# A change to a kernel

A Trainium2 kernel in raw Bass. Each change is traced through the code before it is run; then its result is given, and at the end why.

## The inputs

From the reference program:

~~~python
D_MODEL = 1024
BATCH = 1
SEQ = 256
DEPTH = 2
N_EVEN = (DEPTH + 1) // 2
N_ODD = DEPTH // 2
D_A = D_MODEL // 2
A_CONV = 3
D_B = D_MODEL // 2
POOL_WINDOWS = (2, 4, 8, 16)
POOL_GROUPS = len(POOL_WINDOWS)
POOL_GC = D_B // POOL_GROUPS
EV_IN = 3 * D_A + D_B
EV_MIX = D_A + D_B
D_C = D_MODEL // 2
HEAD_DIM = 64
H_C = D_C // HEAD_DIM
Q_BLOCK = 128
D_D = D_MODEL // 2
D_CONV = 31
OD_IN = 3 * D_C + H_C + 2 * D_D
OD_MIX = D_C + D_D
D_FF = int(math.ceil((8 * D_MODEL / 3) / 256) * 256)
ALPHA = (2.0 * DEPTH) ** 0.25
BETA = (8.0 * DEPTH) ** -0.25
LN_EPS = 1e-5
ATTN_HEADS = 8
ATTN_WIDTH = ATTN_HEADS * HEAD_DIM
GLA_HEADS = 4
GLA_DK = 64
GLA_DV = 128
GLA_K_WIDTH = GLA_HEADS * GLA_DK
GLA_V_WIDTH = GLA_HEADS * GLA_DV
GLA_GATE_RANK = 16
GLA_TAU = 16.0
GLA_CHUNK = 64
MIX_WIDTH = ATTN_WIDTH + GLA_V_WIDTH
IN_WIDTH = 3 * ATTN_WIDTH + 2 * GLA_K_WIDTH + 2 * GLA_V_WIDTH + GLA_GATE_RANK
D_FF_2 = -(-8 * D_MODEL // (3 * 256)) * 256
ROPE_THETA = 500000.0
def setup_inputs(seed=0):
    out = dict(first_inputs(seed))
    for name, value in second_inputs(seed + 1).items():
        if name != "x":
            out[name + "_2"] = value
    return out
def setup_inputs(seed=0):
    import zlib
    import numpy as np
    out = dict(_drawn_inputs(seed))
    spreads = {}
    factors = {'od_cn_b': 3.993}
    for name, (base, spread) in spreads.items():
        noise = np.random.default_rng([zlib.crc32(name.encode()), seed]).standard_normal(out[name].shape)
        drawn = base * np.exp(spread * noise) if base else spread * noise
        out[name] = __import__('jax').numpy.asarray(drawn.astype(out[name].dtype))
    for name, factor in factors.items():
        out[name] = (out[name] * factor).astype(out[name].dtype)
    return out
~~~

## The kernel

This version passes the check below. Parts that the changes do not touch are left out, as marked.

~~~python
from contextlib import ExitStack
import concourse.bass as bass
from concourse import mybir
ALU = mybir.AluOpType
ACT = mybir.ActivationFunctionType
AX_X = mybir.AxisListType.X
F32 = mybir.dt.float32
F32R = mybir.dt.float32r
I32 = mybir.dt.int32
P = 128
D = 1024
SEQ = 256
NT = SEQ // P
KD = D // P
CH = 512
# ... lines 16 to 18 left out
KF = D_FF // P
HALF = D // 2
DEPTH = 2
ALPHA = (2.0 * DEPTH) ** 0.25
LN_EPS = 1e-5
RMS_EPS = 1e-6
HEADS = 8
HD = 64
# ... lines 27 to 32 stand in the diff
GLA_H = 4
GLA_DK = 64
GLA_DV = 128
GLA_SCALE = GLA_DK ** -0.5
GLA_TAU = 16.0
DILATED = ((128, 1), (512, 4), (2048, 16))
WINDOWS = (2, 4, 8, 16)
PAD = 16
LAYERS = ("even", "odd", "hyb", "hyb")
# ... lines 42 to 47 left out
GATES = 8
TINY = {1: (0, GATES), 2: (GATES, RANK), 3: (GATES + RANK, RANK)}
TINY_W = GATES + 2 * RANK
LEVELS = (128, 64, 32, 16, 8, 4, 2, 1)
C_IDENT = 0
C_ONE = C_IDENT + P
C_CAUSAL = C_ONE + 1
C_DIL = C_CAUSAL + P
C_COS = C_DIL + 3 * P
# ... lines 57 to 63 stand in the diff
PARAMS = 16 * 7
N_RAW = 4
N_W = 12
LOOP = 3
def shape_constants():
    import numpy as np
# ... lines 70 to 83 left out
    for t in range(NT):
        c[:, C_COS + ROPE_HALF * t:C_COS + ROPE_HALF * (t + 1)] = np.cos(ang[P * t:P * (t + 1)])
        c[:, C_SIN + ROPE_HALF * t:C_SIN + ROPE_HALF * (t + 1)] = np.sin(ang[P * t:P * (t + 1)])
    for n, m in enumerate(LEVELS[1:]):
        blk = i // (2 * m)
        right = i // m % 2
        c[:, C_LEVEL + P * n:C_LEVEL + P * (n + 1)] = (
# ... lines 91 to 97 stand in the diff
    def at(self, layer, i):
        return self.layers.index(layer) * self.per + i + 1
class Chain:
    def __init__(self, eng, sem):
        self.eng, self.sem, self.n = eng, sem, 0
    def step(self, ins):
        self.n += 1
        ins.then_inc(self.sem, 1)
        return self.n
# ... lines 107 to 116 left out
def blocks_kernel(nc, a, out):
    ctx = ExitStack()
    with ctx:
        top = [1280]
        def place(name, shape, dt, at=None):
            size = 4
            for n in shape[1:]:
                size *= n
            if at is None:
                at = top[0]
                top[0] += (size + 31) // 32 * 32
            return nc.alloc_sbuf_tensor_at(name, list(shape), dt, offset=at), at
        raw, _ = place("raw", [P, N_RAW, 2 * CH], F32)
        w_hi, _ = place("w_hi", [P, N_W, 2 * CH], F32R)
        w_lo, _ = place("w_lo", [P, N_W, 2 * CH], F32R)
        x, _ = place("x", [P, NT, D], F32)
        a_hi, at_a = place("a_hi", [P, KD, SEQ], F32R)
        a_lo, _ = place("a_lo", [P, KD, SEQ], F32R)
        h_hi, at_h = place("h_hi", [P, KF, SEQ], F32R)
        h_lo, at_hl = place("h_lo", [P, KF, SEQ], F32R)
        rows, at_rows = place("rows", [P, 3, D], F32)
        nbuf, _ = place("nbuf", [P, D], F32)
        const, _ = place("const", [P, N_CONST], F32)
        pcol, _ = place("pcol", [P, 4, N_ROWS], F32)
        w_up, _ = place("w_up", [2 * RANK, 2, SEQ], F32)
        tiny_hi, _ = place("tiny_hi", [P, KD, GATES], F32R)
# ... lines 143 to 148 stand in the diff
        assert top[0] <= nc.SBUF_PARTITION_SIZE_BYTES, top[0]
        tiny_raw, _ = place("tiny_raw", [P, KD, TINY_W], F32, at_s)
        prow, _ = place("prow", [N_ROWS, HALF], F32, at_s + 4096)
        squares, _ = place("squares", [P, D], F32, at_s)
        Y_LO = KF - KD
        at_m = at_h + KD * SEQ * 4
        def scratch(name, shape, slot):
            return place(name, shape, F32, int(at_m + 4096 * slot))[0]
# ... lines 157 to 159 left out
        qT, _ = place("qT", [P, 4, SEQ], F32, at_hl + Y_LO * SEQ * 4)
        kT, _ = place("kT", [P, 4, SEQ], F32, at_h)
        p_v = scratch("p_v", [P, NT, CH], 2)
        y_tok = scratch("y_tok", [P, NT, CH], 6)
        N_PROBS = 4
        probs = late("probs", [P, N_PROBS, 3 * P], 0)
        probsT = late("probsT", [P, 2, 3 * P], 6144)
        o_bias, _ = place("o_bias", [P, HEADS, 3 * P], F32, at_rows + 4 * D)
# ... lines 168 to 176 left out
        e_pool = scratch("e_pool", [P, 4, SEQ], 5.75)
        e_y = scratch("e_y", [P, 4, SEQ], 0)
        e_u, _ = place("e_u", [P, 4, PAD + SEQ], F32, at_h)
        e_sA, _ = place("e_sA", [P, 4, PAD + SEQ], F32, at_hl + Y_LO * SEQ * 4)
        e_edge, _ = place("e_edge", [P, 4, PAD], F32, at_hl + (Y_LO + 5) * SEQ * 4)
# ... lines 182 to 194 stand in the diff
        g_qkT = scratch("g_qkT", [P, 4, SEQ], 3)
        g_v = scratch("g_v", [P, NT, CH], 4)
        g_r = scratch("g_r", [P, NT, CH], 5)
        g_o = scratch("g_o", [P, NT, CH], 0)
        g_z, _ = place("g_z", [P, 2, SEQ], F32, at_s)
        g_e, _ = place("g_e", [P, 2, SEQ], F32, at_s + 2048)
        g_b, _ = place("g_b", [P, 2, SEQ], F32, at_s + 4096)
        g_lowT, _ = place("g_lowT", [2 * RANK, SEQ], F32, at_s + 6400)
        g_x = scratch("g_x", [P, 2, 2, SEQ], 6)
        g_att, _ = place("g_att", [P, 2 * GLA_H, P], F32, at_h + 4 * SEQ * 4)
        g_far, _ = place("g_far", [P, GLA_H, P], F32, at_hl + (Y_LO + 4) * SEQ * 4)
        ident = const[:, C_IDENT:C_IDENT + P]
# ... lines 207 to 223 left out
        ps = ctx.enter_context(nc.psum_tensor("ps", [P, 8, CH], F32))
        acc, tb = ps[:, 0:4, :], ps[:, 4:8, :]
        IN_BANK = ((0, 2), (1, 3))
# ... lines 227 to 249 left out
        def sem(name):
            return ctx.enter_context(nc.semaphore(name))
# ... lines 252 to 254 left out
        def stage(name, per, layers=None):
            return Stage(sem(name), per, every if layers is None else layers)
        raw_in = [sem(f"raw_in{i}") for i in range(N_RAW)]
        x_in = [[sem(f"x_in{t}_{h}") for h in range(2)] for t in range(NT)]
        const_in, prow_in, params_in, rows_in, out_done = sem("const_in"), sem("prow_in"), sem("params_in"), sem("rows_in"), sem("out_done")
# ... lines 260 to 272 left out
        scaled2 = stage("scaled2", NT, [k for k in bounds if pre[k]])
        x_sum = stage("x_sum", NT, [k for k in bounds if pre[k]])
        x_ready = stage("x_ready", NT, bounds)
        act_step, dve_step, pool_step = sem("act_step"), sem("dve_step"), sem("pool_step")
        set_up, tiny_high, params_turned, params_out = sem("set_up"), sem("tiny_high"), sem("params_turned"), sem("params_out")
# ... lines 278 to 289 stand in the diff
        qk_turned, q_out, k_out = stage("qk_turned", 4, attn), stage("q_out", 2, attn), stage("k_out", 2, attn)
        logits, lows, weighed = stage("logits", HEADS, attn), stage("lows", HEADS, attn), stage("weighed", HEADS, attn)
        p_turned, attended = stage("p_turned", HEADS, attn), stage("attended", HEADS, attn)
        p_even, p_odd_a, p_odd_v = stage("p_even", HEADS // 2, attn), stage("p_odd_a", HEADS // 2, [1]), stage("p_odd_v", HEADS // 2, hyb)
        shared = stage("shared", NT, attn)
# ... lines 295 to 336 left out
        def tile_done(eng, t, l, phase, c=0):
            if t == 0:
                eng.wait_ge(acc_done, acc_at(l, phase, c))
            else:
                last = {"A": U_A[l] + 3, "B": U_B[l] + KD - 1, "C": U_C[l] + 3, "D": U_D[l] + KF - 1}[phase]
                eng.wait_ge(w_used, c * 4 + (last + 1) if phase in "AC" else last + 1)
# ... lines 343 to 410 left out
        def _(pe):
# ... lines 412 to 489 left out
            def turn_x(kk, t):
# ... lines 491 to 495 left out
                for h in range(2):
# ... lines 497 to 501 left out
                    tr.then_inc(x_turned.sem, 1)
            def turn_blocks(bank, src, col, st):
                for b in range(2):
                    for t in range(NT):
                        tr = nc.tensor.transpose(tb[:, bank, SEQ * b + P * t:SEQ * b + P * (t + 1)],
                                                 src[:, t, col + P * b:col + P * (b + 1)], ident)
                tr.then_inc(st.sem, 1)
            def turn_tile(bank, src, st):
                for b in range(4):
                    tr = nc.tensor.transpose(ps[:, bank, P * b:P * (b + 1)], src[:, P * b:P * (b + 1)], ident)
                tr.then_inc(st.sem, 1)
            def tiny(l, bank, st):
# ... lines 514 to 521 left out
                mm.then_inc(st.sem, 1)
            def low_rank(l, bank, st):
# ... lines 524 to 529 left out
                mm.then_inc(st.sem, 1)
            def even_hook(c, q):
                if (c, q) == (1, 3):
# ... lines 533 to 536 left out
                    tr.then_inc(params_turned, 1)
# ... lines 538 to 549 left out
            def even_rest():
# ... lines 551 to 553 left out
                for i in range(2):
                    for g in range(2 * i, 2 * i + 2):
                        mm = nc.tensor.matmul(tb[:, i, SEQ * (g % 2):SEQ * (g % 2 + 1)], w_grp[:, g, :], e_pool[:, g, :],
                                              start=True, stop=True)
                    mm.then_inc(e_turned.sem, 1)
# ... lines 559 to 569 left out
                out_units(0, range(1, KD), 1)
            def odd_hook(c, q):
                if (c, q) == (0, 2):
# ... lines 573 to 580 stand in the diff
                    turn_qk(1, 0)
                if (c, q) == (4, 1):
                    pe.wait_ge(a_out, out_at(1, 3, 1))
# ... lines 584 to 600 stand in the diff
                pe.wait_ge(shared.sem, shared.at(1, 1))
                out_units(1, range(3), 1)
                for t in range(NT):
# ... lines 604 to 610 left out
            def hyb_hook(l):
                def hook(c, q):
                    if (c, q) == (0, 2):
                        low_rank(l, 0, l_sum)
                    if (c, q) == (1, 1):
                        pe.wait_ge(l_out.sem, l_out.at(l, 0))
                        for b in range(2):
                            mm = nc.tensor.matmul(tb[:, 2, SEQ * b:SEQ * (b + 1)], w_up[:, l - 2, P * b:P * (b + 1)], g_lowT[:, :],
                                                  start=True, stop=True)
                        mm.then_inc(z_done.sem, 1)
# ... lines 621 to 634 left out
            def level(l, n):
# ... lines 636 to 652 left out
                mm.then_inc(g_pair.sem, 1)
# ... lines 654 to 667 left out
            def linear_values(l):
                pe.wait_ge(g_kept.sem, g_kept.at(l, NL))
                pe.wait_ge(a_out, out_at(l, NA[l] - 1, 1))
                for t in range(NT):
                    for h in range(GLA_H):
# ... lines 673 to 675 left out
                        mm = nc.tensor.matmul(acc[:, 1 + 2 * t, cols], g_att[:, kept_at(h, t), :], g_v[:, t, cols],
                                              start=(t == 0), stop=True)
                    mm.then_inc(g_done.sem, 1)
# ... lines 679 to 691 left out
            def head_turn(l, h):
# ... lines 693 to 695 left out
                for i in range(3):
                    tr = nc.tensor.transpose(tb[:, 2 + h % 2, P * i:P * (i + 1)], probs[:, h % N_PROBS, P * i:P * (i + 1)], ident)
                tr.then_inc(p_turned.sem, 1)
            def head_values(l, h):
                pe.wait_ge(p_out(l, h).sem, p_out(l, h).at(l, h // 2))
                cols = slice(HD * h, HD * (h + 1))
                pT = probsT[:, h % 2, :]
                nc.tensor.matmul(acc[:, 0, cols], pT[:, 0:P], p_v[:, 0, cols], start=True, stop=True)
# ... lines 704 to 714 stand in the diff
                if LAYERS[l] == "hyb":
                    pe.wait_ge(g_kept.sem, g_kept.at(l, NL))
                odd = LAYERS[l] == "odd"
# ... lines 718 to 724 stand in the diff
                head_turn(l, 0)
                head_turn(l, 1)
# ... lines 727 to 733 stand in the diff
                    head_values(l, 2 * j + 1)
                    if not odd and j == 2:
                        turn_y(l, g_normed, 0)
# ... lines 737 to 744 stand in the diff
                    pe.wait_ge(ready.sem, ready.at(l, t))
                    turn_tile(y_part(l, first + t)[2], src[:, t, :], y_turned)
            def turn_ffn(l, c, buf):
# ... lines 748 to 750 left out
                for b in range(2):
                    for t in range(NT):
                        tr = nc.tensor.transpose(tb[:, 0, SEQ * b + P * t:SEQ * b + P * (t + 1)],
                                                 glu[:, buf, t, P * b:P * (b + 1)], ident)
                tr.then_inc(h_turned.sem, 1)
# ... lines 756 to 786 left out
        def _(act):
            chain = Chain(act, act_step)
            fed = [0]
            def high(v):
# ... lines 791 to 793 left out
                nc.scalar.activation(w_hi[:, v.slot, :], raw[:, v.raw, :], ACT.Copy).then_inc(w_high, 1)
# ... lines 795 to 798 left out
            def x_split(kk, t, halves=(0, 1)):
                for h in halves:
                    act.wait_ge(x_turned.sem, x_turned.at(kk, 2 * t + h))
                    nc.scalar.activation(a_hi[:, 4 * h:4 * h + 4, P * t:P * (t + 1)],
                                         tb[:, h, :].rearrange("p (b n) -> p b n", b=4), ACT.Copy).then_inc(x_high.sem, 1)
# ... lines 804 to 843 left out
            def chunk_out(l, c, t):
# ... lines 845 to 854 left out
                nc.scalar.activation(dst, bank, f).then_inc(a_out, 1)
            def blocks(bank):
                return tb[:, bank, :].rearrange("p (b n) -> p b n", b=2)
            def even_step(c):
                if c == 1:
                    act.wait_ge(params_turned, 1)
                    nc.scalar.activation(pcol[:, :, :], tb[:, 3, 0:4 * N_ROWS].rearrange("p (b r) -> p b r", b=4),
                                         ACT.Copy).then_inc(params_out, 1)
                    act.wait_ge(e_turned.sem, e_turned.at(0, 1))
                    for i in range(2):
                        nc.scalar.activation(e_cT[:, 2 * i:2 * i + 2, :], blocks(i), ACT.Copy).then_inc(e_act.sem, 1)
                if c == 2:
                    for i in range(2):
                        act.wait_ge(e_turned.sem, e_turned.at(0, 4 + i))
                        nc.scalar.activation(e_u[:, 2 * i:2 * i + 2, PAD:], blocks(i), ACT.Copy).then_inc(e_act.sem, 1)
            def even_rest():
                for g in range(4):
                    act.wait_ge(e_turned.sem, e_turned.at(0, 6 + g // 2))
                    nc.scalar.activation(h_hi[:, 4 + g, :], tb[:, g // 2, SEQ * (g % 2):SEQ * (g % 2 + 1)], ACT.Copy,
                                         scale=pcol[:, g, R_PSCALE:R_PSCALE + 1]).then_inc(e_high.sem, 1)
                for i in range(2):
                    act.wait_ge(e_dve.sem, e_dve.at(0, 2 + i))
                    nc.scalar.activation(h_hi[:, 2 * i:2 * i + 2, :], e_y[:, 2 * i:2 * i + 2, :], ACT.Copy).then_inc(e_high.sem, 1)
# ... lines 878 to 880 left out
                nc.scalar.activation(low_w[:, :, :, 0, :], tiny_raw[:, :, GATES:].rearrange("p k (l r) -> p k l r", l=2),
                                     ACT.Copy).then_inc(tiny_high, 1)
            def odd_step(c, end):
                if c == 1:
                    act.wait_ge(o_fsum.sem, o_fsum.at(1, 0))
# ... lines 886 to 894 stand in the diff
                if c == 3:
                    q_part(1)
                feed(end)
# ... lines 898 to 904 stand in the diff
                act.wait_ge(ready.sem, ready.at(l, 0))
                chain.step(nc.scalar.activation(z_abs, z, ACT.Abs))
                chain.settle()
                chain.step(nc.scalar.activation(e, z_abs, ACT.Exp, scale=-1.0))
                chain.settle()
                nc.scalar.activation(soft, e, ACT.Ln, bias=1.0).then_inc(done.sem, 1)
            def odd_rest():
# ... lines 912 to 920 stand in the diff
                    for b in range(4):
                        ins = nc.scalar.activation(o_y[:, t, b, :], tb[:, t, P * b:P * (b + 1)], ACT.Silu,
                                                   scale=pcol[:, b, R_CNG:R_CNG + 1], bias=pcol[:, b, R_CNB:R_CNB + 1])
                        if b < 3:
                            chain.step(ins)
                    ins.then_inc(o_silu.sem, 1)
                    chain.settle()
                    act.wait_ge(o_silu.sem, o_silu.at(1, t))
                    nc.scalar.activation(h_hi[:, 4:8, P * t:P * (t + 1)], o_y[:, t, :, :], ACT.Copy).then_inc(y_high.sem, 1)
                feed(U_C[1] + 4)
            def hyb_step(l, c, end):
                if c == 0:
                    act.wait_ge(l_sum.sem, l_sum.at(l, 0))
                    nc.scalar.activation(g_lowT[:, :], tb[0:2 * RANK, 0, 0:SEQ], ACT.Copy).then_inc(l_out.sem, 1)
                    feed(end)
                    act.wait_ge(z_done.sem, z_done.at(l, 0))
                    for b in range(2):
                        col = 2 * (l - 2) + b
                        ins = nc.scalar.activation(g_z[:, b, :], tb[:, 2, SEQ * b:SEQ * (b + 1)], ACT.Identity,
                                                   bias=pcol[:, col, R_GLAB:R_GLAB + 1])
                        if b == 0:
                            chain.step(ins)
                    ins.then_inc(z_out.sem, 1)
                    chain.settle()
                    log_sigmoid_part(g_z[:, :, :], g_e[:, :, :], g_b[:, :, :], g_e[:, :, :], z_out, z_log, l)
                if c == 1:
                    for i in range(2):
                        act.wait_ge(gqk_turned.sem, gqk_turned.at(l, 1))
                        nc.scalar.activation(g_qkT[:, 2 * i:2 * i + 2, :], blocks(i), ACT.Copy,
                                             scale=GLA_SCALE if i == 0 else 1.0).then_inc(gqk_out.sem, 1)
# ... lines 951 to 956 left out
            def level_decay(l, n):
# ... lines 958 to 960 left out
                nc.scalar.activation(g_e[:, :, :], g_z[:, :, :], ACT.Exp, scale=1.0 / GLA_TAU).then_inc(g_exp.sem, 1)
# ... lines 962 to 970 left out
            def linear_squares(l):
                for t in range(NT):
                    act.wait_ge(g_done.sem, g_done.at(l, t))
                    for h in range(GLA_H):
                        ins = nc.scalar.activation(nbuf[:, CH * t + P * h:CH * t + P * (h + 1)],
                                                   acc[:, 1 + 2 * t, GLA_DV * h:GLA_DV * (h + 1)], ACT.Square,
                                                   accum_out=g_ssq[:, t, h:h + 1])
                ins.then_inc(g_spread.sem, 1)
            def q_part(l):
# ... lines 980 to 991 stand in the diff
                    nc.scalar.activation(kT[:, 2 * i:2 * i + 2, :], blocks(2 + i), ACT.Copy).then_inc(k_out.sem, 1)
            def turned_weights(l, h):
# ... lines 994 to 996 left out
                nc.scalar.activation(probsT[:, h % 2, :], tb[:, 2 + h % 2, 0:3 * P], ACT.Copy).then_inc(p_out(l, h).sem, 1)
            def weights(l, h):
                at = h % N_PROBS
                act.wait_ge(lows.sem, lows.at(l, h))
                for t, part in enumerate((slice(0, P), slice(P, 3 * P))):
                    ins = nc.scalar.activation(probs[:, at, part], probs[:, at, part], ACT.Exp, scale=-1.0,
                                               bias=low_of[:, at, t:t + 1], accum_out=total[:, t, h:h + 1])
                ins.then_inc(weighed.sem, 1)
            def attention(l):
                odd = LAYERS[l] == "odd"
                for j in range(HEADS // 2):
# ... lines 1008 to 1014 stand in the diff
                        split_y(l, (0,))
                    turned_weights(l, 2 * j)
                    if odd:
                        turned_weights(l, 2 * j + 1)
                if not odd:
                    split_y(l, (1,))
            def split_y(l, which):
                for i in which:
                    b, t, bank = y_part(l, i)
                    act.wait_ge(y_turned.sem, y_turned.at(l, i))
                    nc.scalar.activation(h_hi[:, b:b + 4, P * t:P * (t + 1)],
                                         ps[:, bank, :].rearrange("p (b n) -> p b n", b=4), ACT.Copy).then_inc(y_high.sem, 1)
# ... lines 1027 to 1031 left out
            def ffn_split(l, c):
                act.wait_ge(h_turned.sem, c + h_turned.at(l, 0))
                dst = h_hi[:, :, :].rearrange("p (c b) n -> p c b n", b=2)[:, c, :, :]
                nc.scalar.activation(dst, blocks(0), ACT.Copy).then_inc(h_high.sem, 1)
            params = [(prow[row:row + src.shape[0], :], src, prow_in) for row, src in (
                (R_EVCONV, a["ev_conv_w"][0]), (R_PSCALE, a["ev_pool_scale"]), (R_DW, a["od_dw_w"][0]), (R_DWB, a["od_dw_b"]),
                (R_CNG, a["od_cn_g"]), (R_CNB, a["od_cn_b"]), (R_GLAB, a["gla_b_gate_2"].rearrange("(o l) n -> o (l n)", o=1)))]
            params.append((const[:, P:N_CONST], a["shape_consts"][:, P:N_CONST], const_in))
            params.append((w_grp[:, :, :], a["ev_pool_w"][0].rearrange("g c d -> c g d"), params_in))
# ... lines 1041 to 1046 stand in the diff
            def load_params(n):
                for dst, src, landed in params[:n]:
                    act.dma_start(dst, src).then_inc(landed, 16)
                del params[:n]
# ... lines 1051 to 1113 left out
        def _(dve):
# ... lines 1115 to 1130 left out
            def boundary(k, t, units=0):
# ... lines 1132 to 1174 left out
                else:
# ... lines 1176 to 1183 left out
                    V.tensor_scalar(nbuf[:, :], nbuf[:, :], rstd2[:, t:t + 1], None, ALU.mult).then_inc(x_ready.sem, 1)
# ... lines 1185 to 1193 left out
            def blocks(bank):
                return tb[:, bank, :].rearrange("p (b n) -> p b n", b=2)
            def even_step(c):
                if c == 1:
                    for i in range(2):
                        dve.wait_ge(e_act.sem, e_act.at(0, i))
                        dve.wait_ge(e_turned.sem, e_turned.at(0, 3))
                        V.tensor_tensor(e_m[:, 2 * i:2 * i + 2, :], blocks(2 + i), e_cT[:, 2 * i:2 * i + 2, :], ALU.mult).then_inc(e_dve.sem, 1)
# ... lines 1202 to 1211 left out
                if c == 2:
# ... lines 1213 to 1225 left out
                    dve.wait_ge(const_in, 16 * 2)
# ... lines 1227 to 1233 left out
                    V.tensor_tensor(e_pool[:, :, 0:PAD], e_edge[:, :, :], e_u[:, :, PAD:2 * PAD], ALU.subtract).then_inc(e_pooled.sem, 1)
            def even_rest():
                for g in range(4):
                    dve.wait_ge(e_high.sem, e_high.at(0, 1 + 2 * (g // 2)))
                    V.scalar_tensor_tensor(h_lo[:, Y_LO + 4 + g, :], tb[:, g // 2, SEQ * (g % 2):SEQ * (g % 2 + 1)],
                                           pcol[:, g, R_PSCALE:R_PSCALE + 1], h_hi[:, 4 + g, :].bitcast(F32),
                                           ALU.mult, ALU.subtract).then_inc(e_low.sem, 1)
                feed(U_B[0] + 4)
                for i in range(2):
                    dve.wait_ge(e_turned.sem, e_turned.at(0, 8 + i))
                    V.tensor_tensor(e_y[:, 2 * i:2 * i + 2, :], blocks(2 + i), e_y[:, 2 * i:2 * i + 2, :], ALU.mult).then_inc(e_dve.sem, 1)
                for i in range(2):
                    dve.wait_ge(e_high.sem, e_high.at(0, 4 + i))
                    V.tensor_tensor(h_lo[:, Y_LO + 2 * i:Y_LO + 2 * i + 2, :], e_y[:, 2 * i:2 * i + 2, :],
                                    h_hi[:, 2 * i:2 * i + 2, :].bitcast(F32), ALU.subtract).then_inc(e_low.sem, 1)
                feed(U_C[0])
                dve.wait_ge(tiny_high, 1)
# ... lines 1251 to 1289 stand in the diff
                if c == 3:
                    feed(end)
                    convolve(7)
                if c == 4:
                    feed(end)
                    dve.wait_ge(const_in, 16 * 2)
                    dve.wait_ge(cum_spread, 16)
                    causal = const[:, C_CAUSAL:C_CAUSAL + P].unsqueeze(1).broadcast_to([P, HEADS, P])
                    chain.step(V.tensor_tensor(o_bias[:, :, 0:P], o_bias[:, :, P:2 * P], causal, ALU.add))
# ... lines 1299 to 1305 stand in the diff
                convolve(len(taps))
                for t in range(NT):
                    dve.wait_ge(o_back.sem, o_back.at(1, t))
                    chain.step(V.bn_stats(c_bn[:, t, :], tb[:, 2 + t, :]))
                    chain.settle()
                    V.bn_aggr(c_mv[:, t, :], c_bn[:, t, :]).then_inc(o_spread.sem, 1)
                for t in range(NT):
                    dve.wait_ge(o_scaled.sem, o_scaled.at(1, t))
                    dve.wait_ge(o_spread.sem, o_spread.at(1, t))
                    V.tensor_scalar(o_z[:, t, :], tb[:, 2 + t, :], c_mv[:, t, 0:1], c_rstd[:, t:t + 1], ALU.subtract,
                                    ALU.mult).then_inc(o_normed.sem, 1)
# ... lines 1317 to 1322 left out
            def rope(l):
# ... lines 1324 to 1334 left out
                V.tensor_tensor(x2, prod[:, 2], prod[:, 3], ALU.add).then_inc(roped.sem, 1)
# ... lines 1336 to 1433 left out
            def attention(l, beside):
                tile_done(dve, 1, l, "A", NA[l] - 1)
                for j in range(HEADS // 2):
                    head_lows(l, 2 * j)
                    head_lows(l, 2 * j + 1)
                    if LAYERS[l] == "hyb" and j:
                        turned_weights(l, 2 * j - 1)
                    beside(j)
                if LAYERS[l] == "hyb":
                    split_y(l, (0,))
                    turned_weights(l, HEADS - 1)
                    split_y(l, (1,))
# ... lines 1446 to 1566 left out
def kernel(**inputs):
    import concourse.bacc as bacc
    import numpy as np
    from concourse.bass_utils import run_bass_kernel_spmd
# ... lines 1571 to 1576 stand in the diff
    result = run_bass_kernel_spmd(nc, [arrays], core_ids=[0])
    return result.results[0]["out"]
~~~

## The check

Each version is built for the chip and then run in the instruction-level simulator with its race detector on. The run must end, and the outputs must be finite and agree with the reference within bounds. A version can fail by a data race, a semaphore race, a deadlock, NaN or inf, wrong values, a read of memory that it has not written, or a refusal by the build. The simulator fills memory that was never written with NaN and refuses most reads of bytes that still belong to an earlier tile. The race detector takes semaphore waits and drains, with what follows from them, as order. Queue order serves between TensorE's matmuls and transposes, except in the row-tile case below; on another engine it does not order a compute instruction's write after an earlier compute instruction's read, whatever the distance. It also counts as data races, when nothing orders them, two engines on one PSUM bank and 32-partition quadrant, reads included; two matmuls from different row tiles of one tiling mode into one bank and quadrant; and two Pool instructions in which different Q7 cores both read or both write the same 16 partitions, the cores being counted from each operand's start partition. A wait on an engine's compute instruction covers its earlier compute instructions. Most reads of SBUF or PSUM bytes last written under another tensor's name are refused, padding included.

## Change 1, to the kernel above

~~~diff
--- before.py
+++ after.py
@@ -27,6 +27,7 @@
 SCALE = HD ** -0.5
 MASKED = -1e30
 TAPS = 31
+QUADS = 8
 ROPE_HALF = 8
 ROPE_THETA = 500000.0
 RANK = 16
@@ -57,7 +58,8 @@
 C_SIN = C_COS + NT * ROPE_HALF
 C_LEVEL = C_SIN + NT * ROPE_HALF
 C_POOL = C_LEVEL + (len(LEVELS) - 1) * P
-N_CONST = C_POOL + len(WINDOWS) * PAD
+C_EYE = C_POOL + len(WINDOWS) * PAD
+N_CONST = C_EYE + 32
 R_EVCONV, R_PSCALE, R_DW, R_DWB, R_CNG, R_CNB, R_GLAB = 0, 3, 4, 35, 36, 37, 38
 N_ROWS = 39
 PROW = 16 * 7
@@ -91,7 +93,14 @@
             (blk[:, None] == blk[None, :]) & (right[:, None] == 0) & (right[None, :] == 1))
     for g, w in enumerate(WINDOWS):
         c[:, C_POOL + PAD * g:C_POOL + PAD * (g + 1)] = 1.0 / np.minimum(np.arange(PAD) + 1, w)
+    c[:, C_EYE:C_EYE + 32] = np.tile(np.eye(32), (4, 1))
     return c
+def tap_quads(taps):
+    import numpy as np
+    quads = np.zeros((4 * QUADS, HALF), np.float32)
+    quads[:TAPS] = taps
+    quads = quads.reshape(QUADS, 4, 4, 4, 32).transpose(1, 4, 2, 0, 3)
+    return np.ascontiguousarray(quads.reshape(P, 4, 4 * QUADS)[:, 2:].reshape(P, 2 * 4 * QUADS))
 class Stage:
     def __init__(self, sem, per, layers):
         self.sem, self.per, self.layers = sem, per, layers
@@ -143,6 +152,7 @@
         tiny_lo, _ = place("tiny_lo", [P, KD, GATES], F32R)
         low_w, _ = place("low_w", [P, KD, 2, 2, RANK], F32R)
         fbias, _ = place("fbias", [GATES, 1], F32)
+        quads, _ = place("quads", [P, 2, QUADS, 4], F32)
         stat, _ = place("stat", [P, 160], F32)
         silu, at_s = place("silu", [P, 2, NT, FC], F32)
         glu, _ = place("glu", [P, 2, NT, FC], F32)
@@ -182,13 +192,17 @@
         PADT = TAPS - 1
         o_d1 = scratch("o_d1", [P, NT, CH], 3)
         o_d2 = scratch("o_d2", [P, NT, CH], 4)
-        o_pad = scratch("o_pad", [P, 4, PADT + SEQ], 3)
-        o_acc = scratch("o_acc", [P, 4, SEQ], 5)
+        XW = SEQ + 4 * (QUADS - 1)
+        o_rep = (scratch("o_rep2", [P, NT, 4, 4, 32], 6), scratch("o_rep3", [P, NT, 4, 4, 32], 5))
+        o_pad = scratch("o_pad", [P, 2, PADT + SEQ], 4.125)
+        o_x = (scratch("o_x2", [P, 4, XW], 3), scratch("o_x3", [P, 4, XW], 5))
+        o_w = (place("o_w2", [P, QUADS, 4, 32], F32, at_h + 4 * SEQ * 4)[0],
+               place("o_w3", [P, QUADS, 4, 32], F32, at_hl + (Y_LO + 4) * SEQ * 4)[0])
+        o_acc = (*(scratch(f"o_acc{b}", [P, SEQ], 6.5 + b / 4) for b in range(2)),
+                 scratch("o_acc2", [P, SEQ], 4.6875), scratch("o_acc3", [P, SEQ], 6.125))
         o_z = late("o_z", [P, NT, CH], 6144)
         o_y = late("o_y", [P, NT, 4, P], 10240)
-        N_DIAG = 8
-        PAIR_TAPS = 6
-        o_diag = scratch("o_diag", [P, N_DIAG, P], 6)
+        FIRST_QUADS, PAIR_QUADS = 4, 3
         o_tok = scratch("o_tok", [P, NT, CH], 0)
         o_f, _ = place("o_f", [GATES, 4, SEQ], F32, at_s)
         g_pqk = scratch("g_pqk", [P, NT, CH], 3)
@@ -278,12 +292,13 @@
         tiny_done = sem("tiny_done")
         e_turned, e_act, e_dve = stage("e_turned", 10, [0]), stage("e_act", 4, [0]), stage("e_dve", 4, [0])
         e_pooled, e_high, e_low = stage("e_pooled", 1, [0]), stage("e_high", 6, [0]), stage("e_low", 6, [0])
-        o_gated, o_turned, o_padded = stage("o_gated", 1, [1]), stage("o_turned", 2, [1]), stage("o_padded", 2, [1])
+        o_gated, o_turned, o_padded = stage("o_gated", 3, [1]), stage("o_turned", 3, [1]), stage("o_padded", 1, [1])
         o_fsum, o_fbiased, o_fcum = (stage(n, 1, [1]) for n in ("o_fsum", "o_fbiased", "o_fcum"))
         o_soft = stage("o_soft", 1, [1])
         cum_kept, cum_spread = sem("cum_kept"), sem("cum_spread")
-        o_diagonal, o_tapped = stage("o_diagonal", TAPS, [1]), stage("o_tapped", TAPS, [1])
-        o_fourth = stage("o_fourth", 1, [1])
+        o_built, o_edged, o_quad = stage("o_built", 2, [1]), stage("o_edged", 2, [1]), stage("o_quad", 8, [1])
+        o_tapped, o_fourth = stage("o_tapped", 2, [1]), stage("o_fourth", 2, [1])
+        quads_in = sem("quads_in")
         o_conv, o_back, o_spread, o_scaled = stage("o_conv", 1, [1]), stage("o_back", NT, [1]), stage("o_spread", NT, [1]), stage("o_scaled", NT, [1])
         o_normed, o_silu = stage("o_normed", NT, [1]), stage("o_silu", NT, [1])
         roped = stage("roped", 1, hyb)
@@ -573,8 +588,15 @@
                     tiny(1, 2, o_fsum)
                 if (c, q) == (2, 0):
                     pe.wait_ge(o_gated.sem, o_gated.at(1, 0))
-                    for i in range(2):
-                        turn_blocks(i, o_d1, 2 * P * i, o_turned)
+                    turn_blocks(0, o_d1, 0, o_turned)
+                if (c, q) == (2, 1):
+                    pe.wait_ge(o_gated.sem, o_gated.at(1, 1))
+                    pe.wait_ge(o_fbiased.sem, o_fbiased.at(1, 0))
+                    turn_quads(2, 0)
+                if (c, q) == (2, 3):
+                    pe.wait_ge(o_gated.sem, o_gated.at(1, 2))
+                    pe.wait_ge(o_padded.sem, o_padded.at(1, 0))
+                    turn_quads(0, 1)
                 if (c, q) == (3, 2):
                     pe.wait_ge(o_fbiased.sem, o_fbiased.at(1, 0))
                     pe.wait_ge(a_out, out_at(1, 2, 1))
@@ -584,17 +606,15 @@
                     pe.wait_ge(q_out.sem, q_out.at(1, 1))
                     turn_qk(1, 1)
             def odd_rest():
-                for i in range(2):
-                    pe.wait_ge(o_padded.sem, o_padded.at(1, i))
                 attention(1)
                 turn_y(1, shared, 0)
                 pe.wait_ge(y_low.sem, y_low.at(1, 0))
                 out_units(1, range(2), 0)
                 pe.wait_ge(o_conv.sem, o_conv.at(1, 0))
-                pe.wait_ge(o_fourth.sem, o_fourth.at(1, 0))
+                pe.wait_ge(o_fourth.sem, o_fourth.at(1, 1))
                 for t in range(NT):
                     for b in range(4):
-                        tr = nc.tensor.transpose(tb[:, 2 + t, P * b:P * (b + 1)], o_acc[:, b, P * t:P * (t + 1)], ident)
+                        tr = nc.tensor.transpose(tb[:, 2 + t, P * b:P * (b + 1)], o_acc[b][:, P * t:P * (t + 1)], ident)
                     tr.then_inc(o_back.sem, 1)
                 out_units(1, range(2, 4), 0)
                 pe.wait_ge(y_low.sem, y_low.at(1, 1))
@@ -704,11 +724,24 @@
                 nc.tensor.matmul(acc[:, 2, cols], pT[:, P:2 * P], p_v[:, 0, cols], start=True, stop=False)
                 nc.tensor.matmul(acc[:, 2, cols], pT[:, 2 * P:3 * P], p_v[:, 1, cols], start=False,
                                  stop=True).then_inc(attended.sem, 1)
-            def fourth_block(taps):
-                for k in taps:
-                    pe.wait_ge(o_diagonal.sem, o_diagonal.at(1, k))
-                    nc.tensor.matmul(acc[:, 3, 0:SEQ], o_diag[:, k % N_DIAG, :], o_pad[:, 3, k:k + SEQ], start=(k == 0),
-                                     stop=(k == TAPS - 1)).then_inc(o_tapped.sem, 1)
+            def turn_quads(bank, i):
+                for g in range(4):
+                    for t in range(NT):
+                        tr = nc.tensor.transpose(tb[:, bank + g // 2, SEQ * (g % 2) + P * t:SEQ * (g % 2) + P * (t + 1)],
+                                                 o_rep[i][:, t, g, :, :].rearrange("p j c -> p (j c)"), ident)
+                tr.then_inc(o_turned.sem, 1)
+            def tap_quads_of(steps):
+                for step in steps:
+                    i, q = divmod(step, QUADS)
+                    if q == 0:
+                        pe.wait_ge(o_built.sem, o_built.at(1, i))
+                        pe.wait_ge(o_edged.sem, o_edged.at(1, i))
+                        pe.wait_ge(o_quad.sem, o_quad.at(1, 4 * i + 3))
+                    for g in range(4):
+                        mm = nc.tensor.matmul(acc[32 * g:32 * (g + 1), 1 + 2 * i, 0:SEQ], o_w[i][:, q, g, :],
+                                              o_x[i][:, g, 4 * q:4 * q + SEQ], start=(q == 0), stop=(q == QUADS - 1))
+                    if q == QUADS - 1:
+                        mm.then_inc(o_tapped.sem, 1)
             def attention(l):
                 pe.wait_ge(q_out.sem, q_out.at(l, 1))
                 pe.wait_ge(k_out.sem, k_out.at(l, 1))
@@ -718,7 +751,7 @@
                 pair_logits(l, 0)
                 if odd:
                     pe.wait_ge(a_out, out_at(l, NA[l] - 1, 1))
-                    fourth_block(range(PAIR_TAPS))
+                    tap_quads_of(range(FIRST_QUADS))
                 else:
                     linear_values(l)
                 pair_logits(l, 1)
@@ -727,7 +760,7 @@
                 for j in range(HEADS // 2):
                     last = j == HEADS // 2 - 1
                     if odd:
-                        fourth_block(range(PAIR_TAPS * (j + 1), PAIR_TAPS * (j + 1) + (3 if last else PAIR_TAPS)))
+                        tap_quads_of(range(FIRST_QUADS + PAIR_QUADS * j, FIRST_QUADS + PAIR_QUADS * (j + 1)))
                     head_values(l, 2 * j)
                     if j + 2 < HEADS // 2:
                         pair_logits(l, j + 2)
@@ -737,8 +770,6 @@
                     if not last:
                         head_turn(l, 2 * j + 2)
                         head_turn(l, 2 * j + 3)
-                if odd:
-                    fourth_block(range(PAIR_TAPS * (HEADS // 2) + 3, TAPS))
             def turn_y(l, ready, first):
                 src = g_o if ready is g_normed else o_tok if LAYERS[l] == "odd" else y_tok
                 for t in range(NT):
@@ -886,9 +917,9 @@
                     nc.scalar.activation(o_f[:, 0, :], tb[0:GATES, 2, 0:SEQ], ACT.Identity,
                                          bias=fbias[:, 0:1]).then_inc(o_fbiased.sem, 1)
                     log_sigmoid_part(o_f[:, 0], o_f[:, 1], o_f[:, 2], o_f[:, 3], o_fbiased, o_soft, 1)
-                    act.wait_ge(o_turned.sem, o_turned.at(1, 1))
-                    for i in range(2):
-                        nc.scalar.activation(o_pad[:, 2 * i:2 * i + 2, PADT:], blocks(i), ACT.Copy).then_inc(o_padded.sem, 1)
+                    act.wait_ge(o_turned.sem, o_turned.at(1, 0))
+                    nc.scalar.activation(o_pad[:, :, PADT:], blocks(0), ACT.Copy).then_inc(o_padded.sem, 1)
+                    spread_quads(0, 2)
                 if c == 2:
                     act.wait_ge(o_fcum.sem, o_fcum.at(1, 0))
                     act.dma_start(cum_rows, o_f[:, 1, :]).then_inc(cum_kept, 16)
@@ -898,7 +929,7 @@
                 if c == 2:
                     act.wait_ge(cum_kept, 16)
                     act.dma_start(o_bias[:, :, P:3 * P], cum_rows.partition_broadcast(P)).then_inc(cum_spread, 16)
-                    diagonals(range(N_DIAG))
+                    spread_quads(1, 0)
                 if c == 3:
                     k_part(1)
             def log_sigmoid_part(z, z_abs, e, soft, ready, done, l):
@@ -912,9 +943,10 @@
                 attention(1)
                 for slot, col, row in norm_rows(2)[1:]:
                     act.dma_start(rows[:, slot, col:col + row.shape[0]], row.partition_broadcast(P)).then_inc(rows_in, 16)
-                act.wait_ge(o_tapped.sem, o_tapped.at(1, TAPS - 1))
-                nc.scalar.activation(o_acc[:, 3, :], acc[:, 3, 0:SEQ], ACT.Identity,
-                                     bias=pcol[:, 3, R_DWB:R_DWB + 1]).then_inc(o_fourth.sem, 1)
+                for i in range(2):
+                    act.wait_ge(o_tapped.sem, o_tapped.at(1, i))
+                    nc.scalar.activation(o_acc[2 + i][:, :], acc[:, 1 + 2 * i, 0:SEQ], ACT.Identity,
+                                         bias=pcol[:, 2 + i, R_DWB:R_DWB + 1]).then_inc(o_fourth.sem, 1)
                 split_y(1, (0, 1))
                 for t in range(NT):
                     act.wait_ge(y_turned.sem, y_turned.at(1, 2 + t))
@@ -980,12 +1012,13 @@
                 for i in range(2):
                     act.wait_ge(qk_turned.sem, qk_turned.at(l, i))
                     nc.scalar.activation(qT[:, 2 * i:2 * i + 2, :], blocks(2 + i), ACT.Copy, scale=-SCALE).then_inc(q_out.sem, 1)
-            def diagonals(taps):
-                for k in taps:
-                    if k >= N_DIAG:
-                        act.wait_ge(o_tapped.sem, o_tapped.at(1, k - N_DIAG))
-                    nc.scalar.activation(o_diag[:, k % N_DIAG, :], ident, ACT.Copy,
-                                         scale=pcol[:, 3, R_DW + k:R_DW + k + 1]).then_inc(o_diagonal.sem, 1)
+            def spread_quads(i, bank):
+                act.wait_ge(o_turned.sem, o_turned.at(1, 1 + i))
+                turned = tb[:, bank:bank + 2, :].rearrange("p k (b n) -> p (k b) n", b=2)
+                for j in range(4):
+                    rows_j, n = slice(32 * j, 32 * (j + 1)), min(SEQ, XW - PADT + j)
+                    nc.scalar.activation(o_x[i][rows_j, :, PADT - j:PADT - j + n], turned[rows_j, :, 0:n],
+                                         ACT.Copy).then_inc(o_quad.sem, 1)
             def k_part(l):
                 for i in range(2):
                     act.wait_ge(qk_turned.sem, qk_turned.at(l, 2 + i))
@@ -1008,7 +1041,7 @@
                     weights(l, 2 * j)
                     weights(l, 2 * j + 1)
                     if odd:
-                        diagonals(range(PAIR_TAPS * j + N_DIAG, min(PAIR_TAPS * (j + 1) + N_DIAG, TAPS)))
+                        pass
                     elif j == 0:
                         linear_squares(l)
                     elif j == HEADS // 2 - 1:
@@ -1041,6 +1074,7 @@
             for l, col in ((1, OD_F), (2, HY_LOW), (3, HY_LOW)):
                 c0, w = TINY[l]
                 params.append((tiny_raw[:, :, c0:c0 + w], w_in(l)[:, col:col + w].rearrange("(k p) n -> p k n", p=P), params_in))
+            params.append((quads[:, :, :, :].rearrange("p b q g -> p (b q g)"), a["dw_quads"], quads_in))
             params.append((fbias[:, :], a["od_forget_b"].rearrange("o g -> g o"), params_in))
             for part in range(2):
                 params.append((w_up[RANK * part:RANK * (part + 1), :, :], a["gla_w_gate_up_2"].rearrange("l k n -> k l n"), params_in))
@@ -1251,39 +1285,62 @@
                 V.tensor_tensor(low_w[:, :, :, 1, :], tiny_raw[:, :, GATES:].rearrange("p k (l r) -> p k l r", l=2),
                                 low_w[:, :, :, 0, :].bitcast(F32), ALU.subtract)
                 V.tensor_tensor(tiny_lo[:, :, :], tiny_raw[:, :, 0:GATES], tiny_hi[:, :, :].bitcast(F32), ALU.subtract).then_inc(tiny_done, 1)
-            taps = [(k, b) for k in range(TAPS) for b in range(3)]
+            taps = [(k, b) for k in range(TAPS) for b in range(2)]
             tap_step = {}
             def convolve(n):
                 for _ in range(min(n, len(taps))):
                     k, b = taps.pop(0)
                     w, src = pcol[:, b, R_DW + k:R_DW + k + 1], o_pad[:, b, k:k + SEQ]
                     if k == 0:
-                        ins = V.tensor_scalar(o_acc[:, b, :], src, w, pcol[:, b, R_DWB:R_DWB + 1], ALU.mult, ALU.add)
+                        ins = V.tensor_scalar(o_acc[b][:, :], src, w, pcol[:, b, R_DWB:R_DWB + 1], ALU.mult, ALU.add)
                     else:
                         chain.settle(tap_step[b])
-                        ins = V.scalar_tensor_tensor(o_acc[:, b, :], src, w, o_acc[:, b, :], ALU.mult, ALU.add)
+                        ins = V.scalar_tensor_tensor(o_acc[b][:, :], src, w, o_acc[b][:, :], ALU.mult, ALU.add)
                     if taps:
                         tap_step[b] = chain.step(ins)
                     else:
                         ins.then_inc(o_conv.sem, 1)
+            def edges(i):
+                dve.wait_ge(o_turned.sem, o_turned.at(1, 2 * i))
+                for j in range(4):
+                    chain.step(V.memset(o_x[i][32 * j:32 * (j + 1), :, 0:PADT - j], 0.0))
+                V.memset(o_x[i][96:P, :, XW - 1:XW], 0.0).then_inc(o_edged.sem, 1)
             def odd_step(c, end):
                 if c == 1:
+                    dve.wait_ge(quads_in, 16)
+                    dve.wait_ge(const_in, 16 * 2)
+                    eye = const[:, C_EYE:C_EYE + 32].unsqueeze(1).broadcast_to([P, 4 * QUADS, 32])
+                    for i in range(2):
+                        V.tensor_tensor(o_w[i][:, :, :, :].rearrange("p q g c -> p (q g) c"), eye,
+                                        quads[:, i, :, :].rearrange("p q g -> p (q g)").unsqueeze(2).broadcast_to([P, 4 * QUADS, 32]),
+                                        ALU.mult).then_inc(o_built.sem, 1)
                     dve.wait_ge(a_out, out_at(1, 1, 1))
-                    V.tensor_tensor(o_d1[:, :, :], o_d1[:, :, :], o_d2[:, :, :], ALU.mult).then_inc(o_gated.sem, 1)
+                    V.tensor_tensor(o_d1[:, :, 0:2 * P], o_d1[:, :, 0:2 * P], o_d2[:, :, 0:2 * P], ALU.mult).then_inc(o_gated.sem, 1)
+                    for i in range(2):
+                        for t in range(NT):
+                            part = slice(P * (2 + i), P * (3 + i))
+                            four = [u[:, t, part].rearrange("p (g c) -> p g c", g=4).unsqueeze(2).broadcast_to([P, 4, 4, 32])
+                                    for u in (o_d1, o_d2)]
+                            ins = V.tensor_tensor(o_rep[i][:, t, :, :, :], four[0], four[1], ALU.mult)
+                            if t == 0:
+                                chain.step(ins)
+                        ins.then_inc(o_gated.sem, 1)
                     feed(end - 4)
                     dve.wait_ge(o_soft.sem, o_soft.at(1, 0))
                     chain.step(V.scalar_tensor_tensor(o_f[:, 0, :], o_f[:, 0, :], 0.0, o_f[:, 3, :], ALU.min, ALU.subtract))
                     chain.settle()
                     ones = const[0:GATES, C_ONE:C_ONE + 1].broadcast_to([GATES, SEQ])
                     V.tensor_tensor_scan(o_f[:, 1, :], ones, o_f[:, 0, :], 0.0, ALU.mult, ALU.add).then_inc(o_fcum.sem, 1)
-                    dve.wait_ge(o_turned.sem, o_turned.at(1, 1))
+                    dve.wait_ge(o_turned.sem, o_turned.at(1, 0))
                     chain.step(V.memset(o_pad[:, :, 0:PADT], 0.0))
                     chain.settle()
-                    dve.wait_ge(o_padded.sem, o_padded.at(1, 1))
+                    edges(0)
+                    dve.wait_ge(o_padded.sem, o_padded.at(1, 0))
                     for _ in range(4):
-                        convolve(3)
+                        convolve(2)
                         feed(fed[0] + 1)
                 if c == 2:
+                    edges(1)
                     convolve(8)
                     feed(end)
                     convolve(8)
@@ -1299,7 +1356,7 @@
                     chain.step(V.tensor_tensor(o_bias[:, :, 2 * P:3 * P], o_bias[:, :, 2 * P:3 * P], causal, ALU.add))
                     chain.settle()
             def odd_rest():
-                attention(1, lambda j: convolve(12))
+                attention(1, lambda j: convolve(7))
                 share(1)
                 convolve(4)
                 split_y(1, (0, 1))
@@ -1571,6 +1628,7 @@
     nc = bacc.Bacc("TRN2", target_bir_lowering=False, num_devices=1, dynamic_dma_scratch_size=1024)
     arrays = {name: np.ascontiguousarray(inputs[name]) for name in INPUTS}
     arrays["shape_consts"] = shape_constants()
+    arrays["dw_quads"] = tap_quads(arrays["od_dw_w"][0])
     aps = {name: nc.dram_tensor(name, v.shape, mybir.dt.from_np(v.dtype), kind="ExternalInput").ap() for name, v in arrays.items()}
     out = nc.dram_tensor("out", (1, SEQ, D), F32, kind="ExternalOutput").ap()
     blocks_kernel(nc, aps, out)
~~~

### Trace

1. Hunks in order.
- `QUADS = 8`; `C_EYE`, `N_CONST` +32; the eye fill; `tap_quads` on the host.
- `quads` [P,2,8,4], 256 B.
- `o_rep`, `o_pad`, `o_x`, `o_w`, `o_acc` are laid out anew; `o_diag` goes.
- Stages: `o_gated` 3, `o_turned` 3, `o_padded` 1; `o_built`, `o_edged`, `o_quad`, `o_tapped`, `o_fourth`, `quads_in`.
- PE hooks (2,0), (2,1), (2,3); `odd_rest` reads `o_acc[b]`; `tap_quads_of` replaces `fourth_block`.
- ACT: one `o_pad` copy, `spread_quads(0, 2)` and `(1, 0)`, two `o_fourth` copies; `diagonals` goes.
- The `dw_quads` DMA.
- DVE: two-block `convolve`, `edges`, the `o_w` build, the `o_rep` products, `convolve(7)`.

2. Host data. `tap_quads` gives partition 32j+c, then block, q, g, holding tap 4q+j of channel 32g+c. `[:, 2:]` keeps blocks 2 and 3. The shape (128, 64) equals `quads` flattened. The eye is 32 wide on each of four partition groups. `o_w[i][32j+c, q, g, c']` is tap times delta, which is what the matmul needs.

3. Is the window right? `o_x[32j+c, g, m]` must hold x[m+j-30]. The copy starts at `PADT - j`: for j=0, 30, n=254, ending at 284; j=1: 29, 255, ending at 284; j=2: 28, 256, ending at 284; j=3: 27, 256, ending at 283. Column 283 of rows 96 to 127 is closed by `V.memset(o_x[i][96:P, :, XW - 1:XW], 0.0)`. The last read is q=7, 28+255=283. Tap 31 has weight 0 on a finite 0. The arithmetic holds.

4. Space. Adding the placed tensors, with FC taken as 256 from the two-block transposes of `glu`, gives 223040 B against 229376, so 6336 B remain; the growth is 384 B. No refusal is seen here.

5. Byte ranges in the scratch region, relative to `at_m` (h_hi block 8 up to h_lo block 14, 28672 B):
- `o_d1` 12288–16384, `o_d2` 16384–20480.
- `o_x2` 12288–16832 (4·284·4 = 4544), `o_pad` 16896–19184, `o_acc2` 19200–20224.
- `o_rep3` 20480–24576, `o_x3` 20480–25024, `o_acc3` 25088–26112.
- `o_rep2` 24576–28672, with its t=1 half at 26624–28672.
- `o_acc0` 26624–27648, `o_acc1` 27648–28672.

The tensors that live together late are disjoint. The early ones (`o_d1`, `o_d2`, `o_rep`) lie under the late ones, so each first late write needs an order after the last early read.

6. `o_w2` covers h_hi blocks 4–7, beside `kT` on 0–3; `o_w3` covers h_lo blocks 18–21, beside `qT` on 14–17. ACT rewrites h_hi[4:8] only after `act.wait_ge(o_tapped.sem, o_tapped.at(1, i))` for i=0 and 1, so the matmul readers are finished.

7. Operands. The `o_rep` product has three free dims with a zero step on inputs; `low_w[:, :, :, 1, :]` is written with three free dims in the same instruction. Output partitions 32g with 32 columns are legal column tiles. Each matmul contracts all 128 rows, so there are no different row tiles. Different g are different quadrants, so `start=(q == 0)` clears only its own quadrant of bank 1+2i.

8. PSUM. `turn_quads(2, 0)` writes tb banks 2 and 3. Bank 2 held the forget sums; `pe.wait_ge(o_fbiased.sem, ...)` closes that. `turn_quads(0, 1)` writes banks 0 and 1 after `o_padded`. `turn_qk(1, 0)` at (3,2) overwrites banks 2 and 3 after `a_out` for chunk 2, t=1; whether ACT places that after `spread_quads(0, 2)` depends on its left-out chunk loop. The attention banks follow `q_out` and `k_out`, which ACT issues after both spreads.

9. Does ACT's wait at `spread_quads(0, 2)` hang? It needs PE at (2,1), before ACT's `feed(end)` of step 1. Units up to there must have been fed in step 0. The value of `end` is in left-out lines, so this stays open and unlikely.

10. Could DVE's own memsets overtake its `o_rep` reads of `o_d1` and `o_d2`? Between them stands `chain.step(V.scalar_tensor_tensor(o_f...))` with `chain.settle()`. That wait covers every earlier DVE instruction, the products included. Closed.

11. ACT writes `o_pad` data at 17016–18040 after `o_turned.at(1, 0)`, which follows only the first `o_gated`. The products read `o_d2` t=0 columns 256–511 at 17408–18432. An order exists only if PE's unit before (2,0) needed weights that DVE feeds after the products (`feed(end - 4)`). Those lines are left out; a second possible race.

12. Who reads `o_rep2`, and who overwrites it? The reader is `turn_quads(2, 0)` at PE hook (2,1), signalling `o_turned.at(1, 1)`. DVE writes `o_acc0` and `o_acc1`, the whole t=1 half, in its first `convolve(2)` of step 1 (k=0, b=0 and 1). DVE's waits before it are `o_soft`, `o_turned.at(1, 0)`, then in `edges(0)` `dve.wait_ge(o_turned.sem, o_turned.at(1, 2 * i))`, which for i=0 is at(1, 0) again, and last `o_padded.at(1, 0)`. For i=1 it is at(1, 2), but in step 2.

13. Does any of these imply at(1, 1)? `o_turned.at(1, 0)` comes from hook (2,0), ahead of hook (2,1). `o_padded` is incremented by the ACT copy that stands before `spread_quads(0, 2)`, and only the latter waits for `o_turned.at(1, 1)`. The `feed(fed[0] + 1)` calls come after the first `convolve(2)`. The earlier `feed(end - 4)` precedes the `o_turned` wait and cannot depend on (2,1) without PE having gone past it; nothing printed makes it do so. In the other direction PE waits at (2,1) for `o_gated.at(1, 1)` and `o_fbiased`, neither of which concerns the accumulators. So the PE read of 26624–28672 and the DVE write of the same bytes have no order.

14. The `i=1` side: `edges(1)` waits at(1, 2), after both `turn_quads`, so `o_x3` over `o_rep3` and the head of `o_rep2` is safe from DVE. ACT's writes of `o_x3` wait for at(1, 2) as well.

15. Weighing. Step 13's pair is unordered on the printed lines, whichever side lands first; if DVE lands first the transposes also meet bytes owned by `o_acc0`, a consequence of the same gap. Step 11 is possible but rests on unseen lines, as does step 9. The forecast is a data race between DVE's first taps and PE's transposes of `o_rep2`.

Verdict before the run: it fails with a data race (chance of passing: 6 in 100).

### Result

The version failed with a data race.

~~~text
RaceCondition: Single-core race (core 0)
WRITE(o_pad_98) without proper synchronization with prior op READ(o_d2_95) which is DVE instruction #218, but this WRITE is only synchronized with DVE instructions through #217.
Prior Instruction I-9306 : DVE TensorTensor out=[dt.float32@o_rep2_96_set:[[1024, 128], [1, 512]]] in=[dt.float32@o_d1_94_set+256:[[1024, 128], [32, 4], [0, 4], [1, 32]], dt.float32@o_d2_95_set+256:[[1024, 128], [32, 4], [0, 4], [1, 32]]] op=AluOpType.mult  update:S[dve_step]++1
Current Instruction I-7323 : ACT Activation wait:S[o_turned]>=1 out=[dt.float32@o_pad_98_set+30:[[572, 128], [286, 2], [1, 256]]] in=[dt.float32@ps_set+2048:[[4096, 128], [1, 512]], 0, 1, 0] func=ActivationFunctionType.Copy  update:S[o_padded]++1
~~~

## Trying a fix

Step 11 found it: the ACT write of o_pad_98, waiting S[o_turned]>=1, is ordered through DVE #217, while DVE #218 (I-9306) reads o_d2_95. Waiting for the last o_gated closes both products. Step 13's o_rep2 gap needs its own wait on o_turned.

~~~diff
--- before.py
+++ after.py
@@ -919,4 +919,5 @@
                     log_sigmoid_part(o_f[:, 0], o_f[:, 1], o_f[:, 2], o_f[:, 3], o_fbiased, o_soft, 1)
                     act.wait_ge(o_turned.sem, o_turned.at(1, 0))
+                    act.wait_ge(o_gated.sem, o_gated.at(1, 2))
                     nc.scalar.activation(o_pad[:, :, PADT:], blocks(0), ACT.Copy).then_inc(o_padded.sem, 1)
                     spread_quads(0, 2)
@@ -1337,4 +1338,5 @@
                     edges(0)
                     dve.wait_ge(o_padded.sem, o_padded.at(1, 0))
+                    dve.wait_ge(o_turned.sem, o_turned.at(1, 1))
                     for _ in range(4):
                         convolve(2)
~~~

o_gated.at(1, 2) covers every DVE product before ACT writes o_pad or o_x2; o_turned.at(1, 1) puts the o_rep2 transposes before o_acc0 and o_acc1. DVE issues the products without needing o_padded, so the first wait closes no cycle. The second likely needs no unit beyond those ACT's own wait at spread_quads(0, 2) needs. Hidden feed limits and the left-out bank of y_part, perhaps bank 1, remain the risks. Chance of passing: 69 in 100.

The patched version passed the check.

The run confirms that neither wait deadlocks here; the patched version was not run on a chip. The patch cures the reported race. The overlap it gives up, ACT's `o_pad` copy beside the `o_rep` products and DVE's first taps beside the transposes of `o_rep2`, was overlap on shared bytes. The second wait was not tested alone. "Closes both products" counts short: `o_rep` takes four products. The forecast's remarks on feed units and the `y_part` bank guessed at left-out lines.

## Why change 1 failed

In the passing kernel a single product covered all of `o_d1` and `o_d2` before `o_gated`, so the chain through `o_turned` protected the overlay. Split into parts, the first value vouches for the first part alone. The rule is the check's own, that a wait on an engine's compute instruction covers its earlier compute instructions and not later ones, and the Trainium skill's architecture page gives its ground: engines run in parallel unless a semaphore orders them. A chip is exposed too; how often it would go wrong is not run.

The trace in hindsight. The outcome was reached, but mainly by another pair. Step 11 has exactly the reported one, with correct bytes for it, yet called it "possible" because of left-out feed lines; the message settles that no such order existed. Its range for the `o_pad` data is only the first block's: the copy also writes the second block at 18160–19184, which meets the i=1 product's columns in `o_d2`. Steps 12 and 13 carried the verdict with `o_acc0` and `o_acc1` over the t=1 half of `o_rep2`. No run names that pair, so it is likely rather than shown; the patched version orders it.

Missed: `spread_quads(0, 2)` writes `o_x2` over `o_d1` after only the second `o_gated`, while the i=1 products may still read. The patched version's wait for the last `o_gated` stands before that write too. Step 9's hang doubt is answered by the passing run, which keeps that wait; steps 8 and 9 rested on left-out lines.

To carry over. When one producer instruction is split into parts with their own semaphore values, check every later write laid over its inputs against each part that reads the overwritten bytes, not just against the part whose result the writer consumes.
